# A change to a kernel

A Trainium2 kernel in Tile. Each change is traced through the code before it is run; then its result is given, and at the end why.

## The inputs

From the reference program:

~~~python
D_MODEL = 1024
BATCH = 1
SEQ = 1024
DEPTH = 4
DEC_BATCH = 8
DEC_SEQ = 4
PAST_LEN = 4096
PAGE_SIZE = 128
N_MIXERS = 3
N_LAYERS_A = (DEPTH + 2) // 3
N_LAYERS_B = (DEPTH + 1) // 3
N_LAYERS_C = DEPTH // 3
D_CONV = D_MODEL
CONV_A_WIDTH = 3
N_HEADS = 16
HEAD_DIM = D_MODEL // N_HEADS
N_KV = 2
HPG = N_HEADS // N_KV
D_ATT = N_HEADS * HEAD_DIM
CMP_BLOCK = 32
SLC_BLOCK = 64
CMP_PER_SLC = SLC_BLOCK // CMP_BLOCK
TOP_N = 16
N_LOCAL = 2
WINDOW = 512
Q_BLOCK = 32
NEG_INF = -1e30
FORCE = 1e9
D_RNN = D_MODEL
N_RG_BLOCKS = 4
RG_BLOCK = D_RNN // N_RG_BLOCKS
CONV_C_WIDTH = 4
RG_C = 8.0
ALPHA = (2 * DEPTH) ** 0.25
BETA = (8 * DEPTH) ** -0.25
LN_EPS = 1e-5
kernel_name = 'hybrid_conv_nsa_rglru_deepnorm_step'
~~~

The reference program's inputs, by name, type and shape:

~~~text
x_prompt: float32 [1, 1024, 1024]
x_sample: float32 [8, 4, 1024]
cache_nsa_kv: float32 [1, 320, 128, 4, 2, 64]
cache_nsa_win: float32 [1, 8, 512, 2, 2, 64]
state_conv_a: float32 [2, 8, 2, 1024]
state_lru_h: float32 [1, 8, 1024]
state_lru_conv: float32 [1, 8, 3, 1024]
page_table: int32 [8, 32]
ln_g: float32 [4, 1024]
ln_b: float32 [4, 1024]
a_w_in: float32 [2, 1024, 4096]
a_conv_w: float32 [2, 3, 1024]
a_w_out: float32 [2, 1024, 1024]
b_w_in: float32 [1, 1024, 2864]
b_w_cmp: float32 [1, 2, 32, 2, 64]
b_w_out: float32 [1, 1024, 1024]
c_w_in: float32 [1, 1024, 2048]
c_conv_w: float32 [1, 4, 1024]
c_conv_b: float32 [1, 1024]
c_w_a: float32 [1, 4, 256, 256]
c_b_a: float32 [1, 1024]
c_w_x: float32 [1, 4, 256, 256]
c_b_x: float32 [1, 1024]
c_lam: float32 [1, 1024]
c_w_out: float32 [1, 1024, 1024]
~~~

## The kernel

This version passes the check below. Parts that the changes do not touch are left out, as marked.

~~~python
import heapq
from contextlib import ExitStack, contextmanager
import numpy as np
import concourse.bass as bass
import concourse.tile as tile
from concourse import mybir
F32 = mybir.dt.float32
F32R = mybir.dt.float32r
I32 = mybir.dt.int32
AF = mybir.ActivationFunctionType
ALU = mybir.AluOpType
AX = mybir.AxisListType
PSUM = bass.MemoryType.PSUM
DRAM = bass.MemoryType.DRAM
P = 128
D = 1024
NCH = 8
TP = 1024
TS = 32
T = TP + TS
TC = 352
# ... lines 22 to 26 left out
LNW = 2112
DMA_SCRATCH = 2048
def shape_constants():
# ... lines 30 to 54 left out
    for pr in range(4):
        kb, kt = np.arange(TS) // 4, np.arange(TS) % 4
# ... lines 57 to 95 left out
    def bitcast(self, dt):
        return self.make(lambda r: r.bitcast(dt), self.idx, dtype=dt)
# ... lines 98 to 102 left out
    def rearrange(self, pat, **sizes):
        return self.make(lambda r: r.rearrange(pat, **sizes), regroup(self.idx, pat, sizes))
# ... lines 105 to 155 left out
    def tile(self, shape, dtype, name=None, tag=None, keep=False):
        if not self.rec.on:
            return self.pool.tile(list(shape), dtype, name=name or self.tag, tag=self.tag, bufs=self.bufs)
        if self not in self.rec.rings:
            self.rec.rings.append(self)
        t = Tile(self, tuple(shape), dtype, name or self.tag)
        t.keep = keep
        return View(t, None, None, np.arange(int(np.prod(shape[1:]))).reshape(shape[1:]), 0, shape[0], dtype)
# ... lines 164 to 173 left out
    def tile(self, shape, dtype, name, tag=None, bufs=1):
        tag = tag or name
        if tag not in self.rings:
            self.rings[tag] = Ring(self.rec, self.pool, tag, bufs)
        if bufs > 1 or not self.rec.on:
            return self.rings[tag].tile(shape, dtype, name)
        if tag not in self.views:
            self.views[tag] = self.rings[tag].tile(shape, dtype, name, keep=True)
        return self.views[tag]
# ... lines 183 to 189 left out
class Rec:
# ... lines 191 to 206 left out
        self.keys = {}
# ... lines 208 to 235 left out
    def add(self, eng, real, name, a, k):
        a, k = list(a), dict(k)
        rk, wk = k.pop("rk", ()), k.pop("wk", ())
        out = k.get("out", a[0] if a else None)
        outs = [x for x in (out, k.get("accum_out")) if isinstance(x, View)]
        ins = [x for x in a + list(k.values()) if isinstance(x, View) and not any(x is o for o in outs)]
        def fn():
            f = lambda x: x.real() if isinstance(x, View) else x
            getattr(real, name)(*[f(x) for x in a], **{q: f(x) for q, x in k.items()})
        return self.record(eng, name, self.cost(eng, name, a, k, out), fn, outs, ins, out, rk, wk, a, k)
# ... lines 246 to 305 left out
    def lay(self):
# ... lines 307 to 400 left out
        if len(order) != len(ops):
            done = {id(o) for o in order}
# ... lines 403 to 421 left out
class Trunk:
# ... lines 423 to 438 left out
        self.dp = self.pool("scratch", 1, space=DRAM)
# ... lines 440 to 458 left out
    def big(self, dt=F32, w=LNW):
        return self.bp.tile([P, LNW], dt, name="big")[:, 0:w]
# ... lines 461 to 465 left out
    def ct(self, w=512, dt=F32):
        return self.cc.tile([P, 512], dt, name="c")[:, 0:w]
# ... lines 468 to 491 left out
    def split(self, hi, lo, src, eng_hi="act", eng_lo="dve"):
        nc = self.nc
        if eng_hi == "act":
            nc.scalar.copy(hi, src)
        else:
            nc.vector.tensor_copy(hi, src)
        e = nc.vector if eng_lo == "dve" else nc.gpsimd
        e.tensor_sub(lo, src, hi.bitcast(F32))
# ... lines 500 to 535 left out
    def mm(self, pm):
        return pm.tile([P, 512], F32, name="mm", tag="mm")
    def aux(self, pm, dt=F32):
        return pm.tile([P, 512], dt, name="aux", tag="aux")
    def load_x(self, pm, first=()):
        nc, io = self.nc, self.io
        X = [self.view2(self.xt()) for _ in range(NCH)]
# ... lines 543 to 554 left out
        for grp in (toks[0:3], toks[3:6], toks[6:9]):
# ... lines 556 to 564 left out
    def out_phase(self, pm, wsrc, U, X, ln, lp, res=None, done={}, spill=None, final=None, nxt=()):
# ... lines 566 to 571 left out
        W = {}
# ... lines 573 to 681 left out
    def final_phase(self, pm, wsrc, U, X, ln, lp):
# ... lines 683 to 690 left out
        W, R, gb = {}, {}, []
# ... lines 692 to 708 left out
        def norm(j):
# ... lines 710 to 732 left out
            for h in range(2):
                for i in range(3):
                    r0 = 32 if i == 2 else 0
# ... lines 736 to 799 left out
    def layer_a(self, pm, a, X, lp, side=None, nxt=()):
# ... lines 801 to 803 left out
        U = [None] * NCH
# ... lines 805 to 817 left out
        for c in range(NCH):
# ... lines 819 to 822 left out
            W, hs, th = {}, {}, {}
# ... lines 824 to 916 left out
    def layer_c(self, pm, X, lp):
# ... lines 918 to 922 left out
        U = [None] * NCH
        def conv_in(c, js):
            if c not in UC:
                W = self.get_w(("c", c), lambda: self.load_w(win[:, c * P:(c + 1) * P], ("c", c)))
# ... lines 927 to 1014 left out
        def gate_out(c):
            h2, i = H[c // 2], c % 2
            W = self.load_w(win[:, D + c * P:D + (c + 1) * P], ("z", c))
# ... lines 1018 to 1044 left out
    def make_final(self, pm):
# ... lines 1046 to 1049 left out
        def final(c, j, d):
            for i, (o, n) in enumerate(((0, P), (P, P), (2 * P, 96))):
# ... lines 1052 to 1055 left out
                if c % 4 == 3:
                    r = self.ct(512)
# ... lines 1058 to 1062 left out
                    cs = slice((c // 4) * 512, (c // 4 + 1) * 512)
                    m = min(n, TP - t0)
# ... lines 1065 to 1068 left out
    def cache_setup(self, pm):
        nc, io = self.nc, self.io
        self.raw = self.dp.tile([NB, P, 8, 2, 4, P], F32, name="raw")
        self.kcd = self.dp.tile([P, NB, 256], F32, name="kcd")
        pt = self.cp.tile([NB, 32], I32, name="pt")
        nc.sync.dma_start(pt, io["page_table"])
        st = self.ct(512)
        self.cst("e4", st[:, 0:P])
        nc.vector.tensor_copy(st[0:NB, P:P + 32], pt)
        ps = self.aux(pm)
        nc.tensor.transpose(ps[0:32, 0:NB], st[0:NB, P:P + 32], self.idf[0:NB, 0:NB])
        nc.vector.tensor_copy(st[0:32, 256:256 + NB], ps[0:32, 0:NB])
        ps = self.aux(pm)
# ... lines 1082 to 1091 left out
    def compress(self, lp):
# ... lines 1093 to 1095 left out
        acc = self.big()[:, 0:2048].rearrange("p (b f) -> p b f", b=NB)
        for jg in range(8):
# ... lines 1098 to 1101 left out
            for b in range(NB):
                G = self.big()[:, 0:2048]
# ... lines 1104 to 1120 left out
    def rows_w(self, k2, c0, nw, pool):
        nc = self.nc
        w = (self.wp.tile([P, LNW], F32R, name="w", tag="w") if pool is self.wp else self.big(F32R))
        w = w[:, 0:4 * nw].rearrange("p (a k f) -> p a k f", a=2, k=2)
        st = self.wsl(2 * nw).rearrange("p (k f) -> p k f", k=2)
        nc.sync.dma_start(st, self.io["b_w_in"][0][k2 * 256:(k2 + 1) * 256, c0:c0 + nw].rearrange("(k p) f -> p k f", p=P))
        self.split(w[:, 0], w[:, 1], st, "act", "pool" if (c0, k2) in KLO else "dve")
        return w
    def kv_weights(self, half, k2):
        return self.rows_w(k2, D + 384 * half, 384 + 48 * half, self.wp if k2 < 3 else self.bp)
    def first_b(self):
        return [(("kv", 0, k2), lambda k2=k2: self.kv_weights(0, k2)) for k2 in range(4)]
    def q_stack(self, q, ps, c, sl, n):
        nc = self.nc
        g = c // 4
        rh, rl = slice(64 * g, 64 * g + 64), slice(64 - 64 * g, 128 - 64 * g)
        for hl in range(2):
            sc = -0.125 / float(SLOPES[2 * c + hl])
            src = ps[64 * hl:64 * hl + 64, 0:n]
            nc.scalar.activation(q[rh, hl, sl], src, AF.Copy, scale=sc)
            nc.vector.scalar_tensor_tensor(out=q[rl, hl, sl], in0=src, scalar=sc, in1=q[rh, hl, sl].bitcast(F32), op0=ALU.mult, op1=ALU.subtract)
    def q_tile(self):
        return self.bp.tile([P, LNW], F32R, keep=True)[:, 0:2048].rearrange("p (a n) -> p a n", a=2)
    def b_queries(self, pm, X, W, zs):
        nc = self.nc
        q0 = self.q_tile()
        qt = self.wsl(D)
        for h in range(2):
            ps = self.mm(pm)[0:TS]
            n = 0
            for k in range(NCH):
                w = W(h, k // 2)
                xh, xl = X[k][:, 0, TP:T], X[k][:, 1, TP:T]
# ... lines 1154 to 1157 left out
            if h == 0:
                for j in range(3):
                    ps = self.mm(pm)[:, 0:TC]
                    sl = slice(j * TC, (j + 1) * TC)
                    n = 0
                    for k in range(NCH):
                        w = W(0, k // 2)[:, :, k % 2, 0:P]
# ... lines 1165 to 1168 left out
                    self.q_stack(q0, ps, 0, slice(j * TC, min((j + 1) * TC, TP)), TC if j < 2 else 320)
                w = self.load_w(self.io["b_w_in"][0][:, 1840:1840 + P], slot=self.bp)
                for j in range(3):
                    ps = self.mm(pm)[:, 0:TC]
                    self.dense(ps, w, X, j)
                    th = self.ct(TC)
# ... lines 1175 to 1179 left out
        ps = self.aux(pm)[:, 0:256]
        for c in range(NCH):
            nc.tensor.transpose(ps[:, c * TS:(c + 1) * TS], qt[0:TS, c * P:(c + 1) * P], self.idf[0:TS, 0:TS])
        q2 = self.ct(512, F32R).rearrange("p (a c n) -> p a c n", a=2, c=NCH)
        v = ps.rearrange("p (c n) -> p c n", c=NCH)
        self.split(q2[:, 0], q2[:, 1], v, "act", "dve")
        return q2, q0
    def b_project(self, pm, X, bs, ds):
        nc, io = self.nc, self.io
# ... lines 1189 to 1195 stand in the diff
        GS = ds.tile([P, 48], F32, name="GSm")
        zs = bs.tile([P, TS], F32, name="zs")
        self.zd = self.dp.tile([NCH, P, T], F32, name="zd")
        wcm = self.ct(256)
        for q in range(4):
            nc.sync.dma_start(wcm[32 * q:32 * q + 32].rearrange("j (c f) -> j c f", c=2), io["b_w_cmp"][0].rearrange("c j g d -> j c (g d)"))
        eb = ds.tile([P, 60], F32, name="eb")
        self.cst("eb", eb)
        m31 = ds.tile([P, 1], F32, name="m31")
        self.cst("m31", m31)
        rows_p = io["o_nsa_rows_prompt"][0, 0].rearrange("t c g d -> t (c g d)")
        rows_s = io["o_nsa_rows_sample"][0].rearrange("b t c g d -> (b t) (c g d)")
# ... lines 1208 to 1221 stand in the diff
            if half == 0:
                pc = self.aux(pm)[0:32, 0:256]
                side = iter(())
                WQ = {(0, k2): self.rows_w(k2, 0, 512, self.bp) for k2 in range(4)}
            else:
                V = [kept()[:, 0:2048].rearrange("p (g t f) -> p g t f", g=2, t=8) for _ in range(2)]
            for g4 in ((0, 1, 2) if half == 0 else (2, 0, 1)):
# ... lines 1229 to 1232 left out
                for tt in tts:
                    t0 = tt * P if tt < 8 else T - P
                    ps = self.mm(pm)[:, 0:nw]
# ... lines 1236 to 1243 left out
                    kv = self.ct(nw)
# ... lines 1245 to 1253 left out
                    if tt < 8:
                        if half == 0:
                            nc.sync.dma_start(rows_p[t0:t0 + P, 0:384], kv)
                            pr = self.ct(256)
                            nc.gpsimd.tensor_mul(pr, kv[:, 0:256], wcm)
                            nc.tensor.matmul(pc, eb[:, 28 - 4 * tt:60 - 4 * tt], pr, start=tt == 0, stop=tt == 7)
                        else:
# ... lines 1261 to 1263 left out
                            for br, vc in ((0, 0), (1, 256)):
                                src = kv[:, vc:vc + P].rearrange("p (g d) -> p g d", g=2)
                                self.split(V[br][:, :, tt, 0:64], V[br][:, :, tt, 64:128], src, "dve", "pool")
                    else:
# ... lines 1268 to 1270 left out
                        else:
# ... lines 1272 to 1274 left out
                            vt = self.ct(256)
                            for br, vc in ((0, 0), (1, 256)):
                                nc.vector.tensor_copy(vt[0:32, br * P:(br + 1) * P], smp[:, vc:vc + P])
                                self.split(VN[:, br, 0], VN[:, br, 1], vt[0:32, br * P:(br + 1) * P], "dve", "dve")
                    kn.append(kv)
                kc0 = 256 if half == 0 else 128
                br = half
                off = 32 if br == 0 else 0
                ps = self.aux(pm)
                for i, tt in enumerate(tts):
                    nc.tensor.transpose(ps[:, i * P:(i + 1) * P], kn[i][:, kc0:kc0 + P], self.idf)
                if g4 < 2:
                    put_k(br, ps, off + g4 * 512, 512)
                else:
                    self.split(KN[:, br, 0], KN[:, br, 1], ps[:, 96:128], "act", "dve")
            if half == 0:
# ... lines 1291 to 1297 stand in the diff
                def wq(h, k2):
                    if (h, k2) not in WQ:
                        WQ[h, k2] = self.rows_w(k2, 512 * h, 512, self.bp)
                    return WQ[h, k2]
                q2, q0 = self.b_queries(pm, X, wq, zs)
        for _ in side:
            pass
        first = self.Dc["first"] = self.bp.tile([P, LNW], F32, keep=True)
        for t in range(2):
            self.decode_rows(first, t, 0)
        return dict(K=K, KL=KL, V=V, VC=VC, G=G, zs=zs), q0
    def scores(self, ps, QB, ks, pr, n):
        m = 0
        for s in range(2):
            kh, kl = ks[s]
            for a, k in ((0, kh), (0, kl), (1, kh)):
                self.nc.tensor.matmul(ps[:, 0:n], QB[:, a, 2 * pr + s], k, start=m == 0, stop=m == 5)
                m += 1
    def decode_gates(self, pm, GS, bs):
        nc = self.nc
        ghm = bs.tile([P, 16], F32, name="ghm")
        self.cst("ghm", ghm)
        sel = self.ct(512)
        self.cst("sel", sel)
        gm = bs.tile([32, 48], F32, name="gm")
        nc.vector.tensor_copy(gm, GS[96:128])
        GR = bs.tile([P, 4, 3], F32, name="GR")
        ps = self.aux(pm)
        for pr in range(4):
            nc.tensor.matmul(ps[:, pr * 48:(pr + 1) * 48], sel[0:32, pr * P:(pr + 1) * P], gm, start=True, stop=True)
        gt = self.ct(192)
# ... lines 1329 to 1334 left out
    def decode_prepare(self, pm, q2, GR, KN, VN, bs):
        nc, io = self.nc, self.io
        QB = self.bp.tile([P, LNW], F32R, keep=True)[:, 0:2048].rearrange("p (a b m) -> p a b m", a=2, b=NB)
        nc.gpsimd.memset(QB.bitcast(F32), 0.0)
        for a in range(2):
            for h in range(16):
                g, hh, r0 = h // 8, h % 8, 64 * (h % 2)
                src = q2[r0:r0 + 64, a, h // 2].rearrange("p (r s t) -> p r s t", r=4, s=2)
# ... lines 1343 to 1348 left out
        k3 = bs.tile([P, 384], F32, name="k3")
        a = COLS["cb"][0]
        nc.sync.dma_start(k3, io["cst"][:, a:a + 384])
        tab = self.bp.tile([P, LNW], F32, keep=True)
# ... lines 1353 to 1360 left out
        for pr in range(SEL0):
            yield from self.decode_select(pm, pr, self.ct)
    def decode_select(self, pm, pr, ct):
# ... lines 1364 to 1366 left out
        kcn = ct(512).rearrange("p (s f) -> p s f", s=2)
# ... lines 1368 to 1371 left out
        kk = ct(512, F32R).rearrange("p (a n) -> p a n", a=2)
        self.split(kk[:, 0], kk[:, 1], tp[:, 0:256], "act", "dve")
        ps = self.aux(pm)
        self.scores(ps, QB, [(kk[:, 0, s * P:(s + 1) * P], kk[:, 1, s * P:(s + 1) * P]) for s in range(2)], pr, P)
        sc = ct(512)
# ... lines 1377 to 1382 left out
        ps = self.aux(pm)
# ... lines 1384 to 1406 left out
    def decode(self, stack, pm, B, OS):
        nc, io, rec, Dc = self.nc, self.io, self.rec, self.Dc
        QB, PC, SDM, GR, KN, VN = (Dc[k] for k in ("QB", "PC", "SDM", "GR", "KN", "VN"))
        big = lambda n: Ring(rec, self.bp.pool, "big", n, bufs=self.bp.n)
        rS, rK, rX = big(DN[0]), big(DN[1]), big(DN[2])
# ... lines 1412 to 1417 left out
        bS, bO, bK = pm.part("mm", DN[3]), pm.part("mm", 2), pm.part("mm", 3 - DN[3])
        aux = lambda: self.aux(pm)
        kin, vin, A = {}, {}, [dict() for _ in range(4)]
        def fetch(store, t, c):
            if t % 2 == 0 and t // 2 not in store:
                store[t // 2] = rK.tile([P, LNW], F32)
            return self.decode_rows(store[t // 2], t, c)
        def begin(p):
            a = A[p]
# ... lines 1427 to 1429 left out
            a["S"] = [rS.tile([P, LNW], F32)[:, 0:2048].rearrange("p (g f) -> p g f", g=4) for _ in range(2)]
            for br in range(2):
                ps = aux()
                self.scores(ps, QB, [(KN[:, br, 0], KN[:, br, 1])] * 2, p, TS)
                nc.vector.tensor_tensor_reduce(out=SN[:, 32 * br:32 * br + 32], in0=ps[:, 0:TS], in1=Dc["ntm"][:, 32 * p:32 * p + 32], scale=1.0,
                                               scalar=3e38, op0=ALU.add, op1=ALU.min, accum_out=st[:, 8 + br:9 + br])
# ... lines 1436 to 1462 left out
        def weights(p):
            rec.shift = DSH["weights"]
            a = A[p]
# ... lines 1466 to 1477 left out
        def exps(p, i):
            rec.shift = DSH["exps"]
            st = A[p]["st"]
            f = A[p]["S"][i // 2][:, 2 * (i % 2):2 * (i % 2) + 2].rearrange("p g f -> p (g f)")
            nc.scalar.activation(f, f, AF.Exp, bias=st[:, 11:12], scale=-1.0, accum_out=st[:, 12 + i:13 + i])
        def blocks(ws, vs, cols, n=P):
# ... lines 1484 to 1486 left out
            for i, w in enumerate(ws):
# ... lines 1488 to 1493 left out
            for s in range(2):
                for i in range(k):
                    O, c = cur["O"][s], cur["n"]
                    nc.tensor.matmul(O[:, cols:cols + 256], pt[0:n, i, s].rearrange("p a r -> p (a r)"), vs[s][i], start=c[s] == 0, stop=c[s] == 38)
                    c[s] += 1
        cur = {}
        def value_unit(p, u):
            a = A[p]
# ... lines 1502 to 1505 left out
            if u == 0:
                cur["O"], cur["n"] = [bank(bO) for _ in range(2)], [0, 0]
# ... lines 1508 to 1510 left out
                self.split(vc[:, :, 0], vc[:, :, 1], kcn, "act", "pool")
                blocks([PC[:, p]], [[vc[:, s].rearrange("p a f -> p (a f)")] for s in range(2)], 0)
                for br in range(2):
                    v = VN[:, br].rearrange("p a f -> p (a f)")
                    blocks([SN[:, 512 + 32 * br:544 + 32 * br]], [[v], [v]], 0 if br else 256, 32)
            rec.shift = DSH["vals"]
            v = rX.tile([P, LNW], F32R)[:, 0:2048].rearrange("p (s j a f) -> p s j a f", s=2, j=4, a=2)
# ... lines 1518 to 1524 left out
        def finish(p):
            rec.shift = DSH["fin"]
            st = A[p]["st"]
# ... lines 1528 to 1534 left out
            for s in range(2):
                O = cur["O"][s]
                nc.scalar.copy(os_[:, s], O[:, 0:256])
                nc.vector.scalar_tensor_tensor(out=os_[:, s], in0=O[:, 256:512], scalar=st[:, 24 + s:25 + s], in1=os_[:, s], op0=ALU.mult, op1=ALU.add)
# ... lines 1539 to 1553 left out
        for t in range(36 + LAG):
            rec.shift = DSH["sel"]
            for k, g in enumerate(sel):
# ... lines 1557 to 1575 left out
    def prompt_attention(self, ctx, B, q0, OS, ud, bs, wout, res):
        nc = self.nc
        K, KL, V, VC, G = B["K"], B["KL"], B["V"], B["VC"], B["G"]
# ... lines 1579 to 1587 left out
        slot = [self.big(), self.big(), self.wp.tile([P, LNW], F32, name="w", tag="w")]
        posm = slot[0][:, 0:NPOS]
        self.cst("posm", posm)
        X = []
        ring = [t[:, 0:1696] for t in slot[1:]] + [pp.tile([P, 1696], F32, name=f"pr{i}") for i in range(2)]
        rest = [slot[0][:, NPOS + i * TC:NPOS + (i + 1) * TC] for i in range(2)] + [t[:, 1696:1696 + TC] for t in slot[1:]]
        rest.append(pp.tile([P, TC], F32, name="prest"))
        NR, NHL = 4, 4
        ofs, wst, tht = rest[0:2], rest[2:4], rest[4]
        zt = pp.tile([P, 2 * P], F32, name="zt")
        Q = {0: q0}
        O2 = psO.tile([P, 512], F32, name="O")[:, 0:256]
        plan = Plan(OFF)
        add = plan.add
        cnt = {"A": 0, "T": 0, "HL": 0, "wst": 0}
# ... lines 1603 to 1619 stand in the diff
            sl = float(SLOPES[h])
# ... lines 1621 to 1628 stand in the diff
            pos = posm[:, S0 + 1024 - n:S0 + 1024]
            def fa():
                A = x["A"] = psS.tile([P, 2, 512], F32, name="A")
                if not wide:
                    mm(A[:, 0, 0:n + 32], 0, 0, n + 32)
                else:
                    mm(A[:, 0, 0:c0 + w], 0, 32 - c0, 32 + w)
                    mm(A[:, 1, 0:w], 0, 32 + w, 32 + n)
            def fb():
                A = x["B"] = psS.tile([P, 2, 512], F32, name="A")
                if W <= 512:
                    mm(A[:, 0, 0:W], 1, w0, n)
                else:
                    mm(A[:, 0, 0:320], 1, w0, w0 + 320)
                    mm(A[:, 1, 0:320], 1, w0 + 320, n)
                if c0 == 0:
                    mm(A[:, 0, 320:352], 0, 0, 32)
# ... lines 1646 to 1649 left out
            def ta():
                A = x["A"]
                x["st"] = bs.tile([P, 9], F32, name="ast", tag="ast", bufs=NR)
                if not wide:
                    ttr(S[:, 32:32 + n], A[:, 0, 32:32 + n], pos, 1)
                else:
                    f = A.rearrange("p a b -> p (a b)")
                    ssl = f[:, c0:c0 + 2 * (512 - c0)].rearrange("p (a b) -> p a b", a=2)[:, :, 0:w]
                    ttr(S[:, 32:32 + n].rearrange("p (a b) -> p a b", a=2), ssl, pos.rearrange("p (a b) -> p a b", a=2), 1)
                if c0:
                    tcmp(A[:, 0, 0:32])
            def tb():
                A = x["B"]
                if not c0:
                    tcmp(A[:, 0, 320:352])
                if W <= 512:
                    ttr(S[:, 1056:1056 + W], A[:, 0, 0:W], pos, 2)
                else:
                    ttr(S[:, 1056:1696].rearrange("p (a b) -> p a b", a=2), A[:, :, 0:320],
                        slot[0][:, W0:W0 + 2048].rearrange("p (a b) -> p a b", a=2)[:, :, 0:320], 2)
            def fin(k, a, m):
                st = x["st"]
                nc.scalar.activation(S[:, a:a + m], S[:, a:a + m], AF.Exp, bias=st[:, k:k + 1], scale=-1.0, accum_out=st[:, 3 + k:4 + k])
            def norm(k, a, m):
                st = x["st"]
                nc.gpsimd.tensor_scalar(S[:, a:a + m], S[:, a:a + m], G[:, i, 16 * k + h:16 * k + h + 1], st[:, 6 + k:7 + k], op0=ALU.mult, op1=ALU.mult)
# ... lines 1676 to 1684 stand in the diff
            add("r", "DVE", 90, t, lambda: nc.vector.reciprocal(x["st"][:, 6:9], x["st"][:, 3:6]), r=[ps, pc, pw], w=[("st", s)])
            add("n0", "POOL", 354, t, lambda: norm(0, 0, 32), r=[("st", s)], w=[pc])
            add("n1", "POOL", n * .833 + 327, t, lambda: norm(1, 32, n), r=[("st", s)], w=[ps])
            add("n2", "POOL", W * .833 + 327, t, lambda: norm(2, 1056, W), r=[("st", s)], w=[pw])
        def pv(k, c, i):
            g = c // 4
            blocks = [(0, 0)] + [(1, kb) for kb in range(i + 1)] + [(2, kb) for kb in range(max(0, i - 4), i + 1)]
            slots = [(ty, kb, hl) for ty, kb in blocks for hl in range(2)]
            groups = [slots[a:a + 4] for a in range(0, len(slots), 4)]
            Ss = [ring[(2 * k + q) % NR] for q in range(2)]
            O = O2
            total = len(slots)
            done = [0]
            def tr(x, grp):
                tp = x["tp"] = psT.tile([P, 512], F32, name="T")
                for b, (ty, kb, hl) in enumerate(grp):
                    S = Ss[hl]
                    o = (0, 32 + kb * P, 1056 + kb * P - max(0, (i + 1) * P - 640))[ty]
                    nc.tensor.transpose(tp[:, b * P:(b + 1) * P], S[:, o:o + P], self.idf)
            def hi(x, n):
                x["H"] = self.ct(512, F32R)
                nc.scalar.copy(x["H"][:, 0:n], x["tp"][:, 0:n])
            def lo(x, n):
                x["L"] = self.ct(512, F32R)
                nc.vector.tensor_sub(x["L"][:, 0:n], x["tp"][:, 0:n], x["H"][:, 0:n].bitcast(F32))
# ... lines 1710 to 1719 stand in the diff
                x = {}
                n = len(grp) * P
                d = d0 + PVB * y / len(groups)
                keys = set()
                for ty, kb, hl in grp:
                    keys.add(("S", (2 * k + hl) % NR, ty))
                    if ty == 0:
                        keys.add(("S", (2 * k + hl) % NR, 1))
                kt, kh = nxt("T", 2), nxt("HL", NHL)
# ... lines 1729 to 1735 stand in the diff
            ll = o.bitcast(F32R)
            def half():
                for hl in range(2):
                    nc.scalar.copy(of[64 * hl:64 * hl + 64, 0:P], O[64:128, hl * P:(hl + 1) * P])
            def adds():
                for hl in range(2):
                    rs = slice(64 * hl, 64 * hl + 64)
                    nc.vector.tensor_add(o[rs], O[0:64, hl * P:(hl + 1) * P], of[rs, 0:P])
            ko, kp = ("of", k % 2), ("zp", k % 2)
            z = zt[:, k % 2 * P:(k % 2 + 1) * P]
            add("half", "ACT", 320, dn, half, r=[("O", 0)], w=[ko])
            add("adds", "DVE", 404, dn, adds, r=[("O", 0)], w=[ko])
            add("zin", "DMA", 200, dn, lambda: nc.sync.dma_start(z, zd[c][:, i * P:(i + 1) * P]), r=[("zd", c)], w=[kp])
            emit_u(c, i * P, P, o, z, hh, ll, dn, ko, kp, lambda: of[:, 0:256].rearrange("p (a n) -> p a n", a=2))
        U = [None] * NCH
        def emit_u(c, t0, n, o, z, hi, lo, due, ko, kz, src):
            if c == NCH - 1:
                def part(a):
                    if U[c] is None:
                        U[c] = self.big(F32R)
# ... lines 1756 to 1763 left out
            add("uo", "DMA", 200, due, lambda: nc.sync.dma_start(ud[c][:, :, t0:t0 + n].bitcast(F32), src()), r=[ko], w=[("ud", c)])
        jobs = [x for c in range(1, NCH) for x in (("q", c), ("z", c))]
        nf = 12 * len(jobs)
        def weights(k, due, w, src, gate):
            for i in range(4):
# ... lines 1769 to 1771 left out
                def h(i=i, st=st):
                    if i == 0:
                        w["tile"] = self.wp.tile([P, LNW], F32R, name="w", tag="w")
# ... lines 1775 to 1780 left out
                add("Wd", "DMA", 400, d, lambda st=st, part=part: nc.sync.dma_start(st, part), w=[kp], after=gate(d - 3))
                add("Wh", "ACT", 270, d, h, r=[kp], w=[("W", k % 2)])
                add("Wl", "POOL", 690, d, l, r=[kp], w=[("W", k % 2)])
        def job(k, ty, c):
            col = (1840 if ty == "z" else 0) + c * P
            w = {}
            due = lambda s: FOFF + (12 * k + s) * FSPAN / nf
            def gate(d):
                t = int(d - FAHEAD)
                return [ttr_last[t]] if t in ttr_last else []
            weights(k, due, w, win[:, col:col + P], gate)
            if ty == "q":
                Q[c] = None
            for j in range(3):
                x = {}
                sl = slice(j * TC, (j + 1) * TC)
                def quarter(a, x=x, sl=sl):
                    if a == 0:
                        x["ps"] = psD.tile([P, 512], F32, name="D")[:, 0:TC]
                        x["g"] = self.dense_steps(x["ps"], w["t"], X, sl)
# ... lines 1801 to 1807 stand in the diff
                    rh, rl = slice(64 * g, 64 * g + 64), slice(64 - 64 * g, 128 - 64 * g)
                    n = TC if j < 2 else 320
                    cs = slice(j * TC, j * TC + n)
                    for hl in range(2):
                        sc = -0.125 / float(SLOPES[2 * c + hl])
                        def qh(j=j, hl=hl, sc=sc, x=x, n=n, cs=cs):
                            if j == 0 and hl == 0:
                                Q[c] = self.q_tile()
                            nc.scalar.activation(Q[c][rh, hl, cs], x["ps"][64 * hl:64 * hl + 64, 0:n], AF.Copy, scale=sc)
                        def ql(hl=hl, sc=sc, x=x, n=n, cs=cs):
                            q = Q[c]
                            nc.vector.scalar_tensor_tensor(out=q[rl, hl, cs], in0=x["ps"][64 * hl:64 * hl + 64, 0:n], scalar=sc,
                                                           in1=q[rh, hl, cs].bitcast(F32), op0=ALU.mult, op1=ALU.subtract)
                        add("qh", "ACT", 350, d, qh, r=[("D", 0)], w=[("Q", c, j, hl)] + ([("Qt", c % 2)] if j == 0 and hl == 0 else []))
                        add("ql", "DVE", 440, d, ql, r=[("D", 0), ("Q", c, j, hl)], w=[("Q", c)])
                else:
                    kp, th = "th", tht
                    def zl(x=x, th=th):
                        nc.vector.scalar_tensor_tensor(out=th, in0=th, scalar=1.0, in1=x["ps"], op0=ALU.add, op1=ALU.mult)
                    add("zt", "ACT", 344, d, lambda x=x, th=th: nc.scalar.activation(th, x["ps"], AF.Tanh, scale=0.5), r=[("D", 0)], w=[kp])
                    add("zl", "DVE", 440, d, zl, r=[("D", 0)], w=[kp])
                    add("zo", "DMA", 200, d, lambda th=th, sl=sl: nc.sync.dma_start(zd[c][:, sl], th), r=[kp], w=[("zd", c)])
                    if j == 2:
                        us = bs.tile([P, 2, TS], F32R, name="us", tag=f"us{c % 2}", bufs=1)
                        emit_u(c, TP, TS, OS[:, c], th[:, 320:352], us[:, 0], us[:, 1], d, ("us", c % 2), kp, lambda: us.bitcast(F32))
        fs = []
        jobs_done = 0
        us = bs.tile([P, 2, TS], F32R, name="us", tag="us0", bufs=1)
        emit_u(0, TP, TS, OS[:, 0], B["zs"], us[:, 0], us[:, 1], 2, ("us", 0), "zs", lambda: us.bitcast(F32))
        for k, (c, i) in enumerate([(c, i) for c in range(NCH) for i in TORDER.get(c, range(8))]):
# ... lines 1838 to 1843 left out
            for hl in range(2):
                smax(2 * k + hl, 2 * c + hl, i)
# ... lines 1846 to 1848 left out
        for c in range(2):
            weights(len(jobs) + c, lambda s, c=c: OUT0 - 2 + 4 * c + s / 6, WO[c], wout[:, c * P:(c + 1) * P], lambda d: [])
        def fetch_u(c, j):
            if j == 0:
                U[c] = self.big(F32R)
            sl = slice(j * TC, (j + 1) * TC)
            nc.sync.dma_start(self.view2(U[c])[:, :, sl].bitcast(F32), ud[c][:, :, sl].bitcast(F32))
        for n, (j, c) in enumerate([(j, c) for j in range(3) for c in range(NCH - 1)]):
            t = min(OUT1 + n * OUTE, 127)
            add("Uld", "DMA", 1000, t, lambda c=c, j=j: fetch_u(c, j), r=[("ud", c)], w=[("U", c, j)], after=fs[-1:] + [ttr_last[int(t)]])
        def fetch_x(n, c, j):
            if n == 0:
                Y["t"] = self.big()
# ... lines 1862 to 1866 left out
        for n, (c, j) in enumerate(OUTS):
            x = {}
            add("Uld", "DMA", 400, OUT0 + n / 8, lambda n=n, c=c, j=j: fetch_x(n, c, j), w=[("Y", n)], after=fs[-1:])
            tiles = ([("u7", t) for t in range(0, TP, P) if t < (j + 1) * TC and t + P > j * TC] + ([("u7", TP)] if j == 2 else []))
            def quarter(a, x=x, c=c, j=j):
                if a == 0:
                    x["ps"] = psD.tile([P, 512], F32, name="D")[:, 0:TC]
                    x["g"] = self.dense_steps(x["ps"], WO[c]["t"], late, slice(j * TC, (j + 1) * TC))
# ... lines 1875 to 1881 stand in the diff
        E = mybir.EngineType
        with self.tc.manual_schedule(engines={E.PE, E.Activation, E.DVE, E.Pool}):
            plan.run()
        return U, [w["tile"] for w in WO], Y.pop("t", None)
    def layer_b(self, pm, X, bs, ds):
        OS = bs.tile([P, NCH, TS], F32, name="OS")
        B, q0 = self.b_project(pm, X, bs, ds)
        B.update(OS=OS, q0=q0)
        return B
    def attend(self, B, bs, wout, res):
        nc = self.nc
        real = lambda x: [y.real() for y in x] if isinstance(x, list) else x.real()
        B = {k: real(v) for k, v in B.items()}
        ud = self.dp.tile([NCH, P, 2, T], F32R, name="ud")
        self.rec.forget()
        with ExitStack() as c2:
            self.work(c2, 0, 8)
            return self.prompt_attention(c2, B, B["q0"], B["OS"], ud, bs, wout, res)
    def resume(self, left):
        us, ws, y = left
        for c, w in enumerate(ws):
            self.pre[(1, "out", c)] = self.wp.adopt(w)[:, 0:2048].rearrange("p (a k f) -> p a k f", a=2, k=8)
        U = [self.view2(self.bp.adopt(u)) for u in us]
        done = {}
        if y is not None:
            y = self.bp.adopt(y)
            done = {cj: y[:, n * TC:(n + 1) * TC] for n, cj in enumerate(OUTS)}
        return U, done
# ... lines 1910 to 1912 left out
OUT0, OUTD, OUT1, OUTE = 119.07, 2.4, 114, 0.993
OUTS = ((0, 0), (0, 1), (1, 0), (1, 1))
# ... lines 1915 to 1927 left out
AHEAD = ({"stat": -33.4, 'norm': -141.0, 'w': -1.4},
         {"stat": 26.1, 'norm': -40.6, 'w': -4.3, 'gate': -3.5, 'scan': -32.5, 'conv': -54.1})
# ... lines 1930 to 1935 left out
DSH = dict(sel=7.1, kin=-11.8, begin=-11.6, keys=2.2, score=-10.9, turn=30.4, pv=-26.1, vin=-88.9, first=-37.1, vals=-23.0,
# ... lines 1937 to 1939 left out
OFF = {"A": -0.5, "ta": -0.21, "B": -0.28, "tb": 1.93, "e1": 0.54, "e2": 0.5, "r": 1.92, "n0": -0.55, "n1": 0.7, "n2":
       0.8, "T": 2.4, "H": 0.59, "L": 2, "M": 3.64, "half": 1.41, "adds": 3.35, "zin": 2.81, "um": 4.21, "uh": 5.62,
       "ul": 2.1, "uo": 5, "Wd": -1, "Wh": 0.33, "F": -1.7, "qh": -1.74, "ql": -4.05, "zl": 2.6, "yo": 1.58, "Uld":
       -1.0, "zt": 0.33, "Wl": 0.03, "Xld": 0.82, "Fo": 1.08}
class Plan:
    LAT = {("PE", "ACT"): 200, ("PE", "DVE"): 205, ("ACT", "DVE"): 141, ("ACT", "POOL"): 159, ("ACT", "PE"): 150,
           ("DVE", "ACT"): 192, ("DVE", "PE"): 275, ("DVE", "POOL"): 157, ("POOL", "PE"): 180, ("POOL", "DVE"): 150, ("POOL", "ACT"): 75}
    def __init__(self, off):
        self.off = off
        self.ops, self.wr, self.rd = [], {}, {}
    def add(self, kind, eng, cost, due, fn, r=(), w=(), after=()):
        n = len(self.ops)
        deps = set(after)
        for k in r:
            if k in self.wr:
                deps.add(self.wr[k])
        for k in w:
            if k in self.wr:
                deps.add(self.wr[k])
            deps.update(self.rd.get(k, ()))
        for k in r:
            self.rd.setdefault(k, []).append(n)
        for k in w:
            self.wr[k], self.rd[k] = n, []
        self.ops.append([eng, cost, due + self.off.get(kind, 0.0), fn, sorted(deps)])
        return n
    def run(self):
# ... lines 1967 to 1970 left out
        for i, o in enumerate(ops):
            for d in o[4]:
                out[d].append(i)
        avail = {e: [] for e in ("PE", "ACT", "DVE", "POOL", "DMA")}
        free = {e: 0.0 for e in avail}
        for i, o in enumerate(ops):
            if not left[i]:
                avail[o[0]].append(i)
        order, bus = [], 0.0
        while True:
# ... lines 1981 to 1993 left out
            if e == "DMA":
# ... lines 1995 to 1998 left out
            order.append(i)
            for k in out[i]:
                ke = ops[k][0]
                lat = 0 if ke == e and e != "DMA" else self.LAT.get((e, ke), 150)
                ready[k] = max(ready[k], end + lat)
                left[k] -= 1
                if not left[k]:
                    avail[ke].append(k)
# ... lines 2007 to 2013 left out
    def tile(self, shape, dtype, name, tag):
        return self.rings[tag].tile(shape, dtype, name)
# ... lines 2016 to 2018 left out
def trunk(ctx, tc, io, layers="ABCA"):
    k = Trunk(ctx, tc, io)
    k.setup()
    def banks(stack, name, mm=5, aux=3, **kw):
        return Banks(k.rec, k.pool(name, 1, stack, space=PSUM), dict(mm=mm, aux=aux, **kw))
# ... lines 2024 to 2028 left out
    with ExitStack() as c0:
        bs = k.small(c0)
        if layers[0] == "A":
            with ExitStack() as c1:
                ds = k.small(c1)
                pm = banks(c1, "pm_0")
                with ExitStack() as c2:
                    lp = k.small(c2)
                    k.work(c2, 4, 8)
                    with k.part():
                        X = k.load_x(pm, k.first_a(0))
# ... lines 2040 to 2045 left out
                        U = k.layer_a(pm, 0, X, lp, side, k.first_out(0, io["a_w_out"][0]))
                        k.out_phase(pm, io["a_w_out"][0], U, X, 0, lp, final=None if fin else k.make_final(pm),
                                    spill=xd if hasb else None, nxt=k.first_b() if hasb else ())
                        if hasb:
                            B = k.layer_b(pm, X, bs, ds)
# ... lines 2051 to 2056 left out
    with ExitStack() as c1:
# ... lines 2058 to 2062 left out
        with k.part():
            if hasb:
                U, done = k.resume(left)
                X = [k.view2(k.xt()) for _ in range(NCH)]
                k.out_phase(pm, io["b_w_out"][0], U, X, 1, lp, res=xd, done=done, spill=xc if fin != 1 else None, final=k.make_final(pm) if fin == 1 else None, nxt=() if fin == 1 else k.first_c())
            else:
                X = k.load_x(pm)
                k.params(pm)
            if fin != 1:
                U = k.layer_c(pm, X, lp)
                last = layers[-1] == "C"
                k.out_phase(pm, io["c_w_out"][0], U, X, 2, lp, res=xc if hasb else None, final=k.make_final(pm) if last else None, nxt=() if last else k.first_a(1))
                if not last:
                    U = k.layer_a(pm, 1, X, lp, nxt=k.first_out(3, io["a_w_out"][1]))
# ... lines 2077 to 2103 left out
~~~

## The check

Each version is built for the chip and then run in the instruction-level simulator with its race detector on. The run must end, and the outputs must be finite and agree with the reference within bounds. A version can fail by a data race, a semaphore race, a deadlock, NaN or inf, wrong values, a read of memory that it has not written, or a refusal by the build. The simulator fills memory that was never written with NaN and refuses most reads of bytes that still belong to an earlier tile. Tile gives a tile its slot at its first write; tiles of one tag take their slots in the order in which the code first writes them, while other ready work may be reordered; a deadlock over slots is found when the kernel is built.

## Change 1, to the kernel above

~~~diff
--- before.py
+++ after.py
@@ -1189,7 +1189,9 @@
         kept = lambda: self.bp.tile([P, LNW], F32R, keep=True)
         K = [kept().rearrange("p (g n) -> p g n", g=2) for _ in range(2)]
         KL = kept().rearrange("p (b n) -> p b n", b=2)
-        VC = bs.tile([32, 2, P], F32R, name="VC")
+        VC = bs.tile([P, 2, P], F32R, name="VC")
+        nc.gpsimd.memset(VC.bitcast(F32), 0.0)
+        self.kl1 = self.dp.tile([64, 2, LNW // 2], F32R, name="kl1")
         KN = ds.tile([P, 2, 2, TS], F32R, name="KN")
         VN = ds.tile([32, 2, 2, P], F32R, name="VN")
         G = bs.tile([P, 8, 48], F32, name="G")
@@ -1208,14 +1210,19 @@
         win_p = io["o_nsa_win_prompt"][0, 0].rearrange("t c g d -> t (c g d)")
         win_s = io["o_nsa_win_sample"][0].rearrange("b t c g d -> b t (c g d)")
         def put_k(br, ps, g0, n):
-            off = 32 if br == 0 else 0
             for g in range(2):
                 kd = K[br]
                 r0, r1 = slice(64 * g, 64 * g + 64), slice(64 - 64 * g, 128 - 64 * g)
                 sl = slice(g0, g0 + n)
                 nc.scalar.copy(kd[r0, g, sl], ps[r0, 0:n])
                 nc.scalar.copy(kd[r1, g, sl], ps[r0, 0:n])
-                nc.vector.tensor_sub(KL[r0, br, sl], ps[r0, 0:n], kd[r0, g, sl].bitcast(F32))
+                if g == 0:
+                    for r in (r0, r1):
+                        nc.vector.tensor_sub(KL[r, br, sl], ps[r0, 0:n], kd[r0, g, sl].bitcast(F32))
+                else:
+                    t = self.ct(n, F32R)
+                    nc.vector.tensor_sub(t[r0], ps[r0, 0:n], kd[r0, g, sl].bitcast(F32))
+                    nc.sync.dma_start(self.kl1[:, br, sl].bitcast(F32), t[r0].bitcast(F32))
         for half in range(2):
             nw = 384 + 48 * half
             Wk = [self.get_w(("kv", half, k2), lambda: self.kv_weights(half, k2)) for k2 in range(4)]
@@ -1291,7 +1298,7 @@
                 kc = self.ct(256)
                 nc.vector.tensor_copy(kc[0:32], pc)
                 v = kc[0:32, P:256].rearrange("p (g d) -> p g d", g=2)
-                self.split(VC[:, :, 0:64], VC[:, :, 64:128], v, "dve", "dve")
+                self.split(VC[0:32, :, 0:64], VC[0:32, :, 64:128], v, "dve", "dve")
                 ps = self.aux(pm)
                 nc.tensor.transpose(ps[:, 0:32], kc[0:32, 0:P], self.idf[0:32, 0:32])
                 put_k(0, ps, 0, 32)
@@ -1603,17 +1610,22 @@
         def nxt(k, n):
             cnt[k] += 1
             return (k, (cnt[k] - 1) % n)
-        mmc = lambda n: max(n, 128) / 2.4 + 3
+        mmc = lambda n: 2 * n / 2.26 + 30
         ttr_last = {}
         def fetch_in(c):
             X.append(self.view2(self.xt()))
             nc.sync.dma_start(X[c].bitcast(F32), self.xs[c].bitcast(F32))
         for c in range(NCH):
             add("Xld", "DMA", 3000, XD + c / 8, lambda c=c: fetch_in(c), w=[("X", c)])
+        low = {0: KL}
+        def fetch_low():
+            low[1] = self.big(F32R).rearrange("p (b n) -> p b n", b=2)
+            for r in (slice(0, 64), slice(64, P)):
+                nc.sync.dma_start(low[1][r, :, 0:TP + 32].bitcast(F32), self.kl1[:, :, 0:TP + 32].bitcast(F32))
+        add("Xld", "DMA", 1500, 2, fetch_low, w=["low"])
         def smax(t, h, i):
             g, hl, c = h // 8, h % 2, h // 2
             S = ring[t % NR]
-            kr = slice(64 * g, 64 * g + 64)
             n = (i + 1) * P
             W = min(n, 640)
             w0 = n - W
@@ -1621,8 +1633,8 @@
             x = {}
             def mm(o, br, a, b):
                 q = Q[c]
-                nc.tensor.matmul(o, q[:, hl, i * P:(i + 1) * P], K[br][:, g, a:b], start=True, stop=False)
-                nc.tensor.matmul(o, q[kr, hl, i * P:(i + 1) * P], KL[kr, br, a:b], start=False, stop=True)
+                for m, k in enumerate((K[br][:, g, a:b], low[g][:, br, a:b])):
+                    nc.tensor.matmul(o, q[:, hl, i * P:(i + 1) * P], k, start=m == 0, stop=m == 1)
             wide = n + 32 > 512
             w = n // 2
             c0 = 32 if not wide or w + 32 <= 512 else 0
@@ -1676,9 +1688,10 @@
             s = t % NR
             pc, ps, pw = ("S", s, 0), ("S", s, 1), ("S", s, 2)
             ka, kb = nxt("A", 2), nxt("A", 2)
-            add("A", "PE", 2 * (n + c0) / 2.4 + 12, t, fa, r=[("Q", c)], w=[ka])
+            keys = [("Q", c)] + (["low"] if g else [])
+            add("A", "PE", mmc(n + c0), t, fa, r=keys, w=[ka])
             ttr_last[t] = add("ta", "DVE", n / .96 + 77 + (110 if c0 else 0), t, ta, r=[ka], w=[ps] + ([pc] if c0 else []))
-            add("B", "PE", 2 * (W + 32 - c0) / 2.4 + 12, t, fb, r=[("Q", c)], w=[kb])
+            add("B", "PE", mmc(W + 32 - c0), t, fb, r=keys, w=[kb])
             add("tb", "DVE", W / .96 + 77 + (0 if c0 else 110), t, tb, r=[kb], w=[pw] + ([] if c0 else [pc]))
             add("e1", "ACT", n * .833 + 280, t, lambda: fin(1, 32, n), w=[ps])
             add("e2", "ACT", W * .833 + 280 + 306, t, lambda: (fin(0, 0, 32), fin(2, 1056, W)), w=[pc, pw])
@@ -1710,10 +1723,9 @@
             def mm(x, grp):
                 for y in range(0, len(grp), 2):
                     ty, kb, _ = grp[y]
-                    kk = 32 if ty == 0 else P
                     v = VC[:, g] if ty == 0 else V[ty - 1][:, g, kb]
                     for M in (x["H"], x["L"]):
-                        nc.tensor.matmul(O, v[0:kk], M[0:kk, y * P:(y + 2) * P], start=done[0] == 0, stop=done[0] == total - 1)
+                        nc.tensor.matmul(O, v, M[:, y * P:(y + 2) * P], start=done[0] == 0, stop=done[0] == total - 1)
                         done[0] += 1
             d0 = 2 * k
             for y, grp in enumerate(groups):
@@ -1729,7 +1741,7 @@
                 add("T", "PE", 109 * len(grp), d, lambda x=x, grp=grp: tr(x, grp), r=sorted(keys), w=[kt])
                 add("H", "ACT", n * .833 + 55, d, lambda x=x, n=n: hi(x, n), r=[kt], w=[kh])
                 add("L", "DVE", n / .96 + 70, d, lambda x=x, n=n: lo(x, n), r=[kt], w=[kh])
-                add("M", "PE", 109 * len(grp), d, lambda x=x, grp=grp: mm(x, grp), r=[kh], w=[("O", 0)])
+                add("M", "PE", 120 * len(grp), d, lambda x=x, grp=grp: mm(x, grp), r=[kh], w=[("O", 0)])
             dn = d0 + PVB
             of = ofs[k % 2]
             hh, o = of[:, 0:P].bitcast(F32R), of[:, P:256]
@@ -1801,7 +1813,7 @@
                     next(x["g"], None)
                 for a in range(4):
                     d = due(4 * j + a)
-                    fs.append(add("F", "PE", 895, d, lambda a=a, q=quarter: q(a), r=[("W", k % 2), ("X", 2 * a), ("X", 2 * a + 1)], w=[("D", 0)], after=gate(d)))
+                    fs.append(add("F", "PE", 966, d, lambda a=a, q=quarter: q(a), r=[("W", k % 2), ("X", 2 * a), ("X", 2 * a + 1)], w=[("D", 0)], after=gate(d)))
                 d = due(4 * j + 4)
                 if ty == "q":
                     g = c // 4
@@ -1875,7 +1887,7 @@
                 next(x["g"], None)
             for a in range(4):
                 keys = [("W", (len(jobs) + c) % 2), ("U", 2 * a, j), ("U", 2 * a + 1, j)] + (tiles if a == 3 else [])
-                add("Fo", "PE", 895, OUT0 + OUTD * (n + a / 4), lambda a=a, q=quarter: q(a), r=keys, w=[("D", 0)])
+                add("Fo", "PE", 966, OUT0 + OUTD * (n + a / 4), lambda a=a, q=quarter: q(a), r=keys, w=[("D", 0)])
             def out(x=x, c=c, j=j):
                 nc.vector.scalar_tensor_tensor(out=Y[c, j], in0=Y[c, j], scalar=ALPHA, in1=x["ps"], op0=ALU.mult, op1=ALU.add)
             add("yo", "DVE", 440, OUT0 + OUTD * (n + 1), out, r=[("D", 0)], w=[("Y", n)])
~~~

### Trace

1. The diff in order.
 - `VC` goes from 32 to P partitions, with a Pool memset to 0; a new DRAM tile `kl1` is [64, 2, LNW // 2].
 - `put_k`: for g=0 the low part goes to both halves of `KL`; for g=1 it goes through a tag-"c" tile `t` and a sync DMA to `kl1`.
 - The `VC` split is narrowed to rows 0:32.
 - `mmc` changes, and a "big" tile `low[1]` is filled by two DMAs under key "low".
 - `mm` in `smax` uses full-height operands; A and B gain the key.
 - `pv` contracts over 128 rows for `ty == 0`.
 - The M, F and Fo costs change numbers only.

2. VC. Do rows 32 to 127 add anything to O? `nc.gpsimd.memset(VC.bitcast(F32), 0.0)` covers all 128 rows in SBUF, which Pool may write, and the split then overwrites rows 0:32. The passing `QB` is cleared by the same bitcast memset. The moving operand is now `M[:, ...]`. For `ty == 0`, `tr` transposes `S[:, 0:128]`: columns 0:32 are the compressed block and 32:128 are the first 96 selected columns. Since n is at least 128, `S[:, 32:32 + n]` has been written, and `keys.add(("S", ..., 1))` already orders that read. Rows 32:128 of M are therefore finite and meet zeros. The free size of `VC` is unchanged.

3. put_k, g=0. r0 is 0:64 and r1 is 64:128. Both subtracts read `ps[r0]` in PSUM and `kd[r0, 0]` in SBUF and write `KL[0:64]` and `KL[64:128]`. There is one PSUM input and one SBUF input, and both start at partition 0. Moving the output to another 64-row half is also what `q_stack` does on DVE. `KL` therefore holds the g=0 low part twice.

4. put_k, g=1. r0 is 64:128, and `t[64:128, 0:n]` is written and stored into the 64 rows of `kl1`. Does the new tile of tag "c" close a slot cycle? At this point the transposes of `kn[i]` have been issued, and `t` needs only `ps` and `kd` before its DMA frees it. The ring's depth and the body of `lay` are left out, so no total can be formed; the printed chain has no wait that returns to itself.

5. Is `kl1` usable later, in `attend`? `self.dp` is set from `self.pool(...)`, the same call whose result is passed as a pool to `Banks`; `ud` is made from `self.dp` and used directly in the unrecorded phase. `kl1` thus needs no `.real()`. The Trainium skill (DMA page) says queue order does not order a DMA that reads what another wrote and that its semaphore must be awaited; Tile places that wait because both accesses go through one tile.

6. New score arithmetic. `q` holds the high part in rows 64g to 64g+63 and the low part in the other 64. `K[br][:, g]` holds the high key in both halves, giving (qh + ql)·kh. The second product is q against `low[g]`, with the low key in both halves, giving (qh + ql)·kl. Previously only qh·kl was added, so a tiny extra term appears, in the more accurate direction. `start=m == 0, stop=m == 1` gives one group with two matmuls, as before.

7. Order on "low". `add("Xld", ..., w=["low"])` precedes the smax additions; for c=4..7, g=1 and `keys` contains "low", so A and B follow the fetch. For c=0..3, `low[0]` is `KL`. The lambda looks `low[g]` up when the operation runs, after `fetch_low` has stored it.

8. Slots of "big". Does `low[1]` overfill them? Early, `K`×2, `KL`, `V`×2, q0, two of `slot`, the eight `X`, `low[1]` and a second Q make 18. Late, the passing code held the five kept tiles, two slots, Q, U[7], seven more U from `fetch_u` and Y, about 17. `KL` is now last read at c=3, so late in the run `low[1]` stands in its place. The peak therefore grows by one, to 18, which the ring `bp` just holds.

9. Who writes the bytes that `fetch_low` reads? It reads `self.kl1[:, :, 0:TP + 32]`, which is columns 0:1056 for b=0 and b=1. Writers at br=0: `put_k(0, ps, 0, 32)` gives 0:32, and `off + g4 * 512` with off=32 gives 32:544 and 544:1056. All 1056 columns are covered. Writers at br=1: off=0, so g4=0 gives 0:512 and g4=1 gives 512:1024; g4=2 goes to `KN`. Nothing writes `kl1[:, 1, 1024:1056]`.

10. Consequence of step 9. Both row halves copy 64 x 32 never-written DRAM words into `low[1][:, 1, 1024:1056]`. Does a matmul use them? For br=1, `fb` reads `w0` to `n` with n at most 1024, so the last read ends at 1024 and no score is touched. The values cannot go wrong. The DMA itself, however, is a read of memory that the version has not written, holding NaN. The original `KL` had the same hole at br=1, but nothing read it there.

11. Remaining places. The F32R transfers are bitcast to F32 on both sides, as in `fetch_u`, so no casting DMA arises. Matmul widths keep to the same bank slices. The cost constants move only the issue order, and the Plan's keys still cover the reads.

12. Forecast. Arithmetic, ordering and slots close. The one certain fact on every schedule is that `fetch_low` reads 32 never-written columns of `kl1`. If the simulator checks DMA sources, the run stops there; if it only lets NaN travel, those columns are dead and the version passes. The stated check counts such a read as a failure, which tips the forecast towards that stop, with real doubt.

Verdict before the run: it reads memory that it has not written, or goes out of bounds (chance of passing: 45 in 100).

### Result

The version produced NaN or inf.

~~~text
NonfiniteError: kl1_96 has 2048 nan elements, 1.5151515151515151%
~~~

## Trying a fix

Steps 9 and 10 found this fault: `fetch_low` copies `kl1[:, 1, 1024:1056]`, which no `put_k` writes. The message's 2048 is 64 x 32, and 1.515 % is 2048 of 64 x 2 x 1056. The load must stop at `TP` for branch 1.

~~~diff
--- before.py
+++ after.py
@@ -1622,5 +1622,6 @@
             low[1] = self.big(F32R).rearrange("p (b n) -> p b n", b=2)
             for r in (slice(0, 64), slice(64, P)):
-                nc.sync.dma_start(low[1][r, :, 0:TP + 32].bitcast(F32), self.kl1[:, :, 0:TP + 32].bitcast(F32))
+                for b, m in enumerate((TP + 32, TP)):
+                    nc.sync.dma_start(low[1][r, b, 0:m].bitcast(F32), self.kl1[:, b, 0:m].bitcast(F32))
         add("Xld", "DMA", 1500, 2, fetch_low, w=["low"])
         def smax(t, h, i):
~~~

Branch 0 now loads 1056 written columns and branch 1 loads 1024, so no NaN source remains. The score matmuls read branch 1 only below column 1024, so the unfilled tail of `low[1]` stays unread. Two DMAs become four under the same key and tile, and no slot is added. The remaining doubt is a race or a wrong value later in the attention phase, which the first stop would have hidden. Chance of passing: 87 in 100.

The patched version passed the check.

The pass confirms that with branch 1 cut at `TP` the load meets no unwritten word, and that the first stop hid no later fault that the check can find; the patched version was not run on a chip. The patch cures the fault: the unwritten columns are no longer read. The scores keep the same operands, and every part of the change stays. It gives up one bulk copy per row half for two smaller ones.

## Why change 1 failed

The check fills unwritten memory with NaN, and the run shows that a DMA source holding it stops the run, even where nothing uses the copied words. By the code a chip would copy arbitrary words that no matmul uses, so only the checker objects; this was not run on a chip. In the passing kernel `KL` had the same hole, but only matmuls read it, never past column 1024 there.

The trace in hindsight. The cause was right, but the forecast's heading was not the one reported: it announced a read of never-written memory, and the run reported NaN in `kl1`. Both describe the same access. Steps 9 and 10 decided it.

The result settles the doubt in step 12: the simulator does object to this source, rather than letting NaN travel to dead columns. Step 4 rested on left-out lines for the "c" ring, and step 8 on an approximate slot total; the patched version passes with those lines unchanged, so neither stopped the build or the simulator.

To carry over. When a change adds a DMA that reads a tile, compare its source range with the writers' ranges for every index separately: a bulk copy also reads columns that the compute never used.
